# A change to a kernel

A Trainium2 kernel in Tile. Each change is traced through the code before it is run; then its result is given, and at the end why.

## The inputs

From the reference program:

~~~python
D_MODEL = 1024
BATCH = 1
SEQ = 2048
DEPTH = 1
GLA_HEADS = 4
GLA_DV = 96
GLA_DK = 48
GLA_QK = GLA_HEADS * GLA_DK
GLA_WIDTH = GLA_HEADS * GLA_DV
GLA_RANK = 16
GLA_TAU = 16.0
GLA_CHUNK = 64
DSA_HEADS = 4
DSA_HEAD_DIM = 64
DSA_WIDTH = DSA_HEADS * DSA_HEAD_DIM
DSA_IDX_HEADS = 8
DSA_IDX_DIM = 32
DSA_TOPK = 256
DSA_QBLOCK = 128
S5_GROUPS = 24
S5_GROUP_CH = 16
S5_STATE = 64
S5_WIDTH = S5_GROUPS * S5_GROUP_CH
D_MIX = GLA_WIDTH + DSA_WIDTH + S5_WIDTH
IN_SIZES = (GLA_QK, GLA_QK, GLA_WIDTH, GLA_RANK, GLA_WIDTH,
            DSA_WIDTH, DSA_WIDTH, DSA_WIDTH, DSA_IDX_HEADS * DSA_IDX_DIM, DSA_IDX_DIM, DSA_IDX_HEADS,
            S5_WIDTH)
D_IN = 2616
MOE_GROUPS = 4
MOE_EXPERTS_PER_GROUP = 8
MOE_EXPERTS = MOE_GROUPS * MOE_EXPERTS_PER_GROUP
MOE_TOPK = 2
MOE_HIDDEN = 512
MOE_BLOCK = 128
RMS_EPS = 1e-6
kernel_name = 'hybrid_gla_dsa_s5_hier_moe_block'
~~~

## The kernel

This version passes the check below. Parts that the changes do not touch are left out, as marked.

~~~python
import math
from statistics import NormalDist
from contextlib import ExitStack
import concourse.bass as bass
import concourse.tile as tile
from concourse import mybir
F32 = mybir.dt.float32
F32R = mybir.dt.float32r
BF = mybir.dt.bfloat16
I32 = mybir.dt.int32
U32 = mybir.dt.uint32
AF = mybir.ActivationFunctionType
# ... lines 13 to 16 left out
P = 128
T = 2048
D = 1024
KD = D // P
NB = T // P
# ... lines 22 to 31 left out
def body(tc, x, c, ada_w, ada_b, norm1_g, w_in, gla_gate_w, gla_gate_b, gla_norm_g, dsa_norm_g,
         s5_a_re, s5_a_im, s5_log_step, s5_b_re, s5_b_im, s5_c_re, s5_c_im, s5_d, s5_glu_w,
         s5_glu_b, s5_norm_g, w_out, norm2_g, router_grp_w, router_grp_b, router_exp_w,
# ... lines 35 to 38 left out
    V, S, G, TE = nc.vector, nc.scalar, nc.gpsimd, nc.tensor
    con = es.enter_context(tc.tile_pool(name="con", bufs=1))
    dr = es.enter_context(tc.tile_pool(name="dr", bufs=1, space=DRAM))
# ... lines 42 to 56 left out
    ident = con.tile([P, P], F32, name="ident")
    V.tensor_scalar(ident, jmp, 0.0, None, op0=OP.is_equal)
    ones = con.tile([P, P], F32, name="ones")
    V.memset(ones, 1.0)
    mod_d = dr.tile([4, D], F32, name="mod_d")
# ... lines 62 to 70 left out
    S.activation(th, cc, AF.Tanh, scale=0.5)
# ... lines 72 to 91 left out
    def modulate_sum(u, pool):
        cs = slice(2 * D + u * 256, 2 * D + u * 256 + 256)
# ... lines 94 to 101 left out
    def modulate_row(u, acc, pool, pr):
        r, c = u // 4, u % 4
        for k in range(2):
            TE.matmul(pr, ones[:, 0:1], acc[:, k], start=(k == 0), stop=(k == 1))
        ab = pool.tile([1, 256], F32, name="ab", bufs=1)
        nc.sync.dma_start(ab, ada_b[0:1, 2 * D + u * 256:2 * D + u * 256 + 256])
        V.scalar_tensor_tensor(ab, pr, 1.0 if r == 2 else 0.0, ab, op0=OP.add, op1=OP.add)
        nc.sync.dma_start(mod_d[r:r + 1, c * 256:c * 256 + 256], ab)
# ... lines 110 to 125 left out
    mask_d = dr.tile([NB, P, T], BF, name="mask_d")
    score_d = dr.tile([NB, P, T], F32, name="score_d")
    wsrc = w_in[0].rearrange("(k p) f -> p k f", p=P)
    def split(dst_hi, dst_lo, src):
        S.activation(dst_hi, src, AF.Copy)
        V.tensor_sub(dst_lo, src, dst_hi.bitcast(F32))
    def mm3(ps, st, mv, k, last, first=0):
        TE.matmul(ps, st[0], mv[0], start=(k == first), stop=False)
        TE.matmul(ps, st[0], mv[1], start=False, stop=False)
        TE.matmul(ps, st[1], mv[0], start=False, stop=(k == last))
    def load_split(stage, dst, segs, n, off=0, tag="wstage", bufs=2, eng=None):
        kn = KD * P // max(n, P) // (2 if n % P else 1)
        kn = 1 << (kn.bit_length() - 1)
        for k0 in range(0, KD, kn):
# ... lines 140 to 144 left out
            S.activation(d[0], w, AF.Copy)
# ... lines 146 to 149 left out
    def tok_weights(job, w2, stage, **kw):
        off, segs = 0, []
        for src, n, _, _ in job:
            segs.append((wsrc[:, :, src:src + n], off))
            off += n
        load_split(stage, w2, segs, off, **kw)
    def tok_block(job, b, xh, xl, w2, pool, ps):
        N = sum(n for _, n, _, _ in job)
        for k in range(KD):
            mm3(ps[:, :N], (xh(k), xl(k)), (w2[0][:, k, :N], w2[1][:, k, :N]), k, KD - 1)
        ot = pool.tile([P, 512], F32, name="ot", bufs=2)
        off = 0
        for _, n, dst, c0 in job:
            o, p_ = ot[:, off:off + n], ps[:, off:off + n]
            if dst is r_d:
                S.activation(o, p_, AF.Tanh, scale=0.5)
                V.scalar_tensor_tensor(o, o, 1.0, p_, op0=OP.add, op1=OP.mult)
            else:
                S.activation(o, p_, AF.Copy)
            nc.sync.dma_start(dst[b * P:(b + 1) * P, c0:c0 + n], o)
            off += n
    fail = con.tile([P, NB], F32, name="fail")
# ... lines 172 to 176 left out
    smu = con.tile([P, NB], F32, name="smu")
    ssq = con.tile([P, NB], F32, name="ssq")
# ... lines 179 to 187 left out
    iwa = ts_.tile([P, NB, 8], F32, name="iwa")
    iws = ts_.tile([P, NB, 8], F32, name="iws")
    GS, RLB = 2, 3
    def scores(b, iqs, i):
# ... lines 192 to 194 left out
        for g0 in range(0, len(segs), GS):
            for h in range(8):
                for j, (s0, sl) in enumerate(segs[g0:g0 + GS]):
# ... lines 198 to 200 left out
                    S.activation(rl[:, :sl], pi[:, :sl], AF.Relu, scale=iwa[:, b, h:h + 1])
# ... lines 202 to 204 left out
        jq = ts_.tile([P, T // 4], BF, name="jq")
        for fn, acc in ((AF.Square, ssq), (AF.Copy, smu)):
# ... lines 207 to 212 left out
    for h in range(4):
        for j in range(4):
            V.tensor_copy(zs[:, j // 2, h, j], ident[:, h * 32:(h + 1) * 32])
# ... lines 216 to 218 left out
    for j in range(2):
        V.tensor_copy(selk[:, j * 64:(j + 1) * 64], ident[0:64, 0:64])
# ... lines 221 to 231 left out
    def sweep1(ch):
# ... lines 233 to 235 left out
        jk = s1.tile([P, D], BF, name="jk", bufs=1)
        for i in range(2):
            xi = s1.tile([P, D], F32, name="xi", bufs=3)
            nc.sync.dma_start(xi, x[0, t0 + i * P:t0 + (i + 1) * P])
            S.activation(jk, xi, AF.Square, accum_out=ss[:, i:i + 1])
            xs.append(xi)
        V.tensor_scalar(ss, ss, 1.0 / D, EPS, op0=OP.mult, op1=OP.add)
# ... lines 243 to 247 left out
        for k0 in range(0, KD, 4):
            ht = s1.tile([P, KD * P], F32, name="ht", tag="ht").rearrange("p (k c) -> p k c", c=C1)
            for k in range(k0, k0 + 4):
                pt = s1p.tile([P, 2, C1], F32, name="pt", tag="pt", bufs=2)[:, 0]
                for i in range(2):
                    TE.transpose(pt[:, i * P:(i + 1) * P], xs[i][:, k * P:(k + 1) * P], ident)
                S.activation(ht[:, k - k0], pt, AF.Identity, scale=gain[:, k:k + 1], bias=modc[:, 0, k:k + 1])
# ... lines 255 to 258 left out
        for m in (2, 0, 1):
# ... lines 260 to 263 left out
            if m < 2:
                qh = s1.tile([P, 2, C1], F32R, name="qh", bufs=1)
                split(qh[:, 0], qh[:, 1], pp)
                for h in range(0, 4, 2):
# ... lines 268 to 271 left out
                    if h:
                        S.activation(iqs[:, m * 4 + h:m * 4 + h + 2], pq, AF.Copy)
                    else:
                        V.tensor_copy(iqs[:, m * 4 + h:m * 4 + h + 2], pq)
            else:
# ... lines 277 to 282 left out
                S.activation(lr, pp[32:48], AF.Copy)
# ... lines 284 to 287 left out
                for i in range(2):
                    TE.transpose(pw[:, i], iw[:, i * P:(i + 1) * P], ident[0:8, 0:8])
                S.activation(iwa[:, ch * 2:ch * 2 + 2], pw, AF.Abs, scale=1.0 / 16.0)
# ... lines 291 to 302 left out
    if stop == "score":
        for b in range(2, NB):
# ... lines 305 to 310 left out
    with tc.tile_pool(name="gg", bufs=1, side="right") as gg, \
# ... lines 312 to 335 left out
        S.activation(ta, ta, AF.Exp, scale=-1.0)
        S.activation(ta, ta, AF.Ln, bias=1.0)
# ... lines 338 to 351 left out
    with tc.tile_pool(name="s5a", bufs=1, side="right") as s5, \
# ... lines 353 to 378 left out
        x1, x2, q, z, den, t1 = s24("x1"), s24("x2"), s24("q"), s24("z"), s24("den"), s24("t1")
        nat = s5.tile([NG, 7, 2, NS], F32, name="nat", bufs=1)
        V.tensor_scalar(x1, ar, dt, None, op0=OP.mult)
        V.tensor_scalar(x2, ai, dt, None, op0=OP.mult)
        def sincos(ang, mul):
# ... lines 384 to 392 left out
            S.activation(co, z, AF.Sin, scale=0.5)
# ... lines 394 to 396 left out
        exp_(t1, x1, [NG, NS])
# ... lines 398 to 414 left out
        V.tensor_scalar(t1, x1, float(LC), None, op0=OP.mult)
# ... lines 416 to 421 left out
        for i in range(7):
            TE.transpose(ptp[:, i], nat[:, i].rearrange("g a n -> g (a n)"), ident[0:NG, 0:NG])
# ... lines 424 to 460 left out
        for j, X in enumerate((X0, X1)):
            pt = s5p.tile([P, 3 * P], F32, name="pct", tag="a", bufs=2)
            for a in range(3):
                TE.transpose(pt[:, a * P:(a + 1) * P], cn[:, a, j], ident)
# ... lines 465 to 491 left out
    h2_d = dr.tile([T + 1, D], F32, name="h2_d")
    yp_d = dr.tile([T + 1, D], F32, name="yp_d")
    iota32 = con.tile([P, NE], F32, name="iota32")
    G.iota(iota32, pattern=[[1, NE]], base=0, channel_multiplier=0, allow_small_or_imprecise_dtypes=True)
    tokc = con.tile([P, NB], F32, name="tokc")
    G.iota(tokc, pattern=[[P, NB]], base=0, channel_multiplier=1, allow_small_or_imprecise_dtypes=True)
    with tc.tile_pool(name="ini", bufs=1, side="right") as ini:
# ... lines 499 to 502 left out
        z0 = ini.tile([1, D], F32, name="z0")
# ... lines 504 to 507 left out
    fp = p2x.enter_context(tc.tile_pool(name="fp", bufs=1))
    fpp = p2x.enter_context(tc.tile_pool(name="fpp", bufs=1, space=PSUM))
    WB = 3
    def sweep2(job):
# ... lines 512 to 515 left out
        elif job[1] is dqk_d:
            load_split(fp, w2, [(wsrc[:, :, job[0]:job[0] + 512], 0)], 512, bufs=WB)
        else:
# ... lines 519 to 521 left out
            for k0 in range(0, KD, 2):
                for j in range(2):
                    S.activation(wv[j][:, k0:k0 + 2, :, 48:], zz[:, k0:k0 + 2], AF.Copy)
# ... lines 525 to 528 left out
                S.activation(d[0], w, AF.Copy)
                G.tensor_sub(d[1], w, d[0].bitcast(F32))
        for ch in range(T // C1):
            t0 = ch * C1
            xx = [[], []]
            for k0 in range(0, KD, 4):
                xr = fp.tile([P, 4, C1], F32, name="xr", tag="xr", bufs=4)
                nc.sync.dma_start(xr, hT_d[k0:k0 + 4, :, t0:t0 + C1].rearrange("k p t -> p k t"))
                for j in range(2):
                    xx[j].append(fp.tile([P, 4, C1], F32R, name=f"xx{j}", bufs=3))
                S.activation(xx[0][-1], xr, AF.Copy)
                G.tensor_sub(xx[1][-1], xr, xx[0][-1].bitcast(F32))
            if feat:
                ft = fp.tile([P, 4, C1], F32, name="ft", tag="xr", bufs=4)
                for m in range(4):
# ... lines 544 to 547 left out
                    S.activation(ft[:, m], pp, AF.Copy)
# ... lines 549 to 556 left out
    tk = tkx.enter_context(tc.tile_pool(name="tk", bufs=1, side="right"))
    scr_len = [7 * P, 26 * P, 42 * P, 58 * P]
    def select(g):
# ... lines 560 to 565 left out
        mu, sq = smu[:, blks[0]:blks[0] + n_b], ssq[:, blks[0]:blks[0] + n_b]
# ... lines 567 to 582 left out
        V.tensor_mul(mu, mu, w)
        V.tensor_mul(sq, sq, w)
        V.tensor_mul(f, mu, mu)
# ... lines 586 to 589 left out
        V.scalar_tensor_tensor(lb, sd, -5.0, mu, op0=OP.mult, op1=OP.add)
        V.scalar_tensor_tensor(hb, sd, 7.0, mu, op0=OP.mult, op1=OP.add)
        V.tensor_mul(f, sd, zc)
        V.tensor_add(t, mu, f)
# ... lines 594 to 598 left out
        for it in range(NIT):
            V.tensor_scalar(nt, t, -1.0, None, op0=OP.mult)
            na = n_b // 2
            for n, b in enumerate(blks):
                nk = (b + 1) * P
                if n < na:
                    j1 = tk.tile([P, T], BF, name="j1", bufs=1)
                    S.activation(j1[:, :nk], scr_ap(b), AF.Sign, bias=nt[:, n:n + 1], accum_out=cnt[:, n:n + 1])
                else:
                    j2 = tk.tile([P, T], BF, name="j2", bufs=1)
# ... lines 609 to 662 left out
        for n, b in enumerate(blks):
            nk = (b + 1) * P
            mk = tk.tile([P, T], BF, name="mk", bufs=3)
            V.tensor_scalar(mk[:, :nk], scr_ap(b), ntau[:, n:n + 1], -BIG, op0=OP.is_lt, op1=OP.mult)
            nc.sync.dma_start(mask_d[b, :, :nk], mk[:, :nk])
# ... lines 668 to 677 left out
    if stop == "topk":
        for b in range(2, NB):
# ... lines 680 to 688 left out
    with tc.tile_pool(name="fb", bufs=1) as fb, tc.tile_pool(name="fbp", bufs=1, space=PSUM) as fbp:
        pf = fbp.tile([P, NB], F32, name="pf")
        TE.matmul(pf, ones, fail, start=True, stop=True)
        fl = fb.tile([P, NB + 1], F32, name="fl")
        V.tensor_scalar(fl[:, 0:NB], pf, 0.5, None, op0=OP.is_gt)
        V.tensor_reduce(fl[:, NB:NB + 1], fl[:, 0:NB], op=OP.max, axis=AX)
        fi = fb.tile([P, NB + 1], I32, name="fi")
        V.tensor_copy(fi, fl)
        _, (nf,) = nc.values_load_multi_w_load_instructions(fi[0:1, NB:NB + 1], min_val=0, max_val=1)
        with tc.For_i(0, nf, 1):
            for b in range(2, NB):
                nk = (b + 1) * P
                _, (fv,) = nc.values_load_multi_w_load_instructions(fi[0:1, b:b + 1], min_val=0, max_val=1)
                with tc.If(fv > 0):
# ... lines 703 to 711 left out
                    mk = fb.tile([P, T], BF, name="mkf")
                    V.tensor_scalar(mk[:, :nk], cur[:, :nk], -2.0e38, -BIG, op0=OP.is_gt, op1=OP.mult)
                    nc.sync.dma_start(mask_d[b, :, :nk], mk[:, :nk])
# ... lines 715 to 718 left out
    gt2r = con2.tile([P, D], F32, name="gt2r")
# ... lines 720 to 725 left out
    with tc.tile_pool(name="s5", bufs=2) as s5:
        ud = u_d.rearrange("(h n i) c -> n h i c", h=2, i=LC)
        yd = y_d.rearrange("(h n i) c -> n h i c", h=2, i=LC)
        for gb in range(NG // GB):
# ... lines 730 to 732 left out
            for h in range(2):
                u0 = s5.tile([P, LC, GB * GC], F32, name="u0", bufs=1)
                nc.sync.dma_start(u0, ud[:, h, :, gc])
                S.activation(un[:, h].rearrange("p g j c -> p j g c"),
                             u0.rearrange("p j (g c) -> p j g c", g=GB), AF.Copy)
            va, vb, za, zb = [s5.tile([P, GB, LC, GC], F32, name=f"{n_}", bufs=1 if n_ < "w" else 2)
                              for n_ in ("va", "vb", "za", "zb")]
            for k in range(LC):
                for dst, f0, s0, f1, s1_, sub, slot, pw_ in (
                        (va, B0, 1, B1, 1, False, LC - 1 - k, k), (vb, B0, 1, B1, -1, True, LC - 1 - k, k),
                        (za, X0, 1, X1, -1, True, k, k + 1), (zb, X1, 1, X0, 1, False, k, k + 1)):
                    E_ = G if dst is va or dst is vb else V
                    t4 = s5.tile([P, GB, GC], F32, name="t4g" if E_ is G else "t4v")
                    pr_, pi_ = pa[:, pw_, gs], pb[:, pw_, gs]
                    if dst is vb:
# ... lines 748 to 766 left out
            for g in range(GB):
                pt = s5p.tile([P, 2, P], F32, name="pvt", tag="a", bufs=4)
                TE.transpose(pt[:, 0], va[:, g].rearrange("p s c -> p (s c)"), ident)
                TE.transpose(pt[:, 1], vb[:, g].rearrange("p s c -> p (s c)"), ident)
                S.activation(win[:, g], pt, AF.Copy)
# ... lines 772 to 775 left out
            for g in range(GB):
                V.scalar_tensor_tensor(kt[:, g], ident[:, P - GC:], dcol[:, gb * GB + g:gb * GB + g + 1], pk[:, g],
                                       op0=OP.mult, op1=OP.add)
            mk_ = s5.tile([P, GB, LC, GC], F32, name="mk_")
            for i in range(LC):
                pm = s5p.tile([P, GB, GC], F32, name="pm", tag="a", bufs=4)
                TE.matmul(pm, shf[:, i], kt, start=True, stop=True)
                S.activation(mk_[:, :, i], pm, AF.Copy)
            yo = s5.tile([P, 2, LC, GB * GC], F32, name="yo", bufs=1)
            NS_ = 3
            for g0 in range(0, GB, NS_):
# ... lines 787 to 789 left out
                for n in range(NS_):
                    pu = s5p.tile([P, NCK], F32, name="pu", tag="a", bufs=4)
                    for h in range(2):
                        TE.transpose(pu[:, h * P:(h + 1) * P], un[:, h, g0 + n].rearrange("p j c -> p (j c)"), ident)
                    S.activation(ut[:, n], pu, AF.Copy)
# ... lines 795 to 809 left out
                for n in range(NS_):
                    g = g0 + n
                    py = s5p.tile([P, 2, P], F32, name="py", tag="a", bufs=4)
# ... lines 813 to 820 left out
                    S.activation(yo[:, :, :, g * GC:(g + 1) * GC], py.rearrange("p h (i c) -> p h i c", i=LC), AF.Copy)
# ... lines 822 to 831 left out
    dc = dcx.enter_context(tc.tile_pool(name="dc", bufs=1))
# ... lines 833 to 835 left out
    vv = dc.tile([P, NB, HS, 2, 64], F32R, name="vv")
    i2 = dc.tile([P, 64], F32, name="i2")
    V.tensor_copy(i2[0:64], ident[0:64, 0:64])
    V.tensor_copy(i2[64:P], ident[64:P, 64:P])
    dgc = dc.tile([P, 2], F32, name="dgc")
    with nc.allow_non_contiguous_dma(reason="256 numbers"):
        nc.sync.dma_start(dgc, dsa_norm_g[0].rearrange("(k p) -> p k", p=P))
    mixT_d = dr.tile([NB, P, 8, P], F32, name="mixT_d")
    with tc.tile_pool(name="glc", bufs=1) as glc, tc.tile_pool(name="gl", bufs=2) as gl, \
# ... lines 845 to 852 left out
        for q4 in range(NB // 4):
# ... lines 854 to 857 left out
            for i in range(4):
# ... lines 859 to 861 left out
                S.activation(sq, sq, AF.Tanh, scale=math.sqrt(2.0 / math.pi) * 0.044715)
                V.scalar_tensor_tensor(y4[:, i], sq, 1.0, y4[:, i], op0=OP.add, op1=OP.mult)
                pt = glp.tile([P, 4, P], F32, name="pt", tag="a", bufs=4)[:, 0:3]
                for k in range(3):
                    TE.transpose(pt[:, k], y4[:, i, k * P:(k + 1) * P], ident)
                yt = gl.tile([P, 3, P], F32, name="yt")
                S.activation(yt, pt, AF.Copy)
# ... lines 869 to 872 left out
                S.activation(sq, sq, AF.Tanh, scale=0.5)
# ... lines 874 to 877 left out
            mt = gl.tile([P, 4, 3, P], F32, name="mt")
            for i in range(4):
                V.tensor_scalar(o4[:, i], o4[:, i], rs[:, i:i + 1], None, op0=OP.mult)
            for k in range(3):
                pt = glp.tile([P, CH], F32, name="ptk", tag="a", bufs=4)
                for i in range(4):
                    TE.transpose(pt[:, i * P:(i + 1) * P], o4[:, i, k * P:(k + 1) * P], ident)
                S.activation(mt[:, :, k], pt.rearrange("p (b t) -> p b t", b=4), AF.Copy, scale=ngc[:, k:k + 1])
            nc.sync.dma_start(mixT_d[q4 * 4:q4 * 4 + 4, :, 3:6].rearrange("b p k t -> p b k t"), mt)
    with tc.tile_pool(name="gac", bufs=1, side="right") as gac, tc.tile_pool(name="ga", bufs=2, side="right") as ga, \
# ... lines 888 to 901 left out
        def gla_prep(ch):
# ... lines 903 to 913 left out
            S.activation(o.eb, o.enb, AF.Exp, scale=1.0 / 16.0)
            S.activation(o.enb, o.enb, AF.Exp, scale=-1.0 / 16.0)
# ... lines 916 to 923 left out
        def gla_block(o, i):
            bs = slice(i * P, (i + 1) * P)
            pt = gap.tile([P, 2, P], F32, name="pt", tag="a", bufs=2)
            for p_ in range(2):
                TE.transpose(pt[:, p_], o.kd[:, p_, bs], ident)
            kt = ga.tile([P, 2, P], F32, name="kt")
            S.activation(kt, pt, AF.Copy)
# ... lines 931 to 941 left out
            for j in range(2):
                js = slice(j * 64, (j + 1) * 64)
                for p_ in range(2):
                    cur, nxt = Sb[p_][j], Sb[p_][1 - j]
# ... lines 946 to 949 left out
                    for h in range(2):
                        hs = slice(h * 64, (h + 1) * 64)
                        V.scalar_tensor_tensor(nxt[hs, h], cur[hs, h],
# ... lines 953 to 959 left out
        def gla_tail(o, ch):
# ... lines 961 to 967 left out
            mt = ga.tile([P, 2, 3, P], F32, name="mt", bufs=1)
            for k in range(3):
                pt = gap.tile([P, C1], F32, name="ptk", tag="a", bufs=2)
                for i in range(2):
                    TE.transpose(pt[:, i * P:(i + 1) * P], o.rt[:, i, k * P:(k + 1) * P], ident)
                S.activation(mt[:, :, k], pt.rearrange("p (b t) -> p b t", b=2), AF.Copy, scale=gcol[:, k:k + 1])
            nc.sync.dma_start(mixT_d[ch * 2:ch * 2 + 2, :, 0:3].rearrange("b p k t -> p b k t"), mt)
# ... lines 975 to 984 left out
    for ch in range(NCH):
        cs = slice(ch * CH, (ch + 1) * CH)
        for p_ in range(2):
# ... lines 988 to 991 left out
            S.activation(KH[:, p_ * 2:p_ * 2 + 2, cs], kd, AF.Copy)
# ... lines 993 to 998 left out
        for b in range(4):
            S.activation(vv[:, ch * 4 + b, :, 0], vr[:, b], AF.Copy)
            G.tensor_sub(vv[:, ch * 4 + b, :, 1], vr[:, b], vv[:, ch * 4 + b, :, 0].bitcast(F32))
    dsx.close()
    if stop == "mix":
        for k in range(6):
            nc.sync.dma_start(dbg["mixT"][k].rearrange("p (b t) -> b p t", t=P), mixT_d[:, :, k])
        dcx.close()
        es.close()
        return
    scat = []
    def route(b0, n, pps):
        pool = con2
        bs = slice(b0, b0 + n)
        def rt(shape, nm, d=F32):
            return pool.tile([P, RB] + shape, d, name=nm, tag="r_" + nm, bufs=1)[:, 0:n]
        def sm(nm):
            return pool.tile([P, RB], F32, name=nm, tag="r_" + nm, bufs=1)[:, 0:n]
        def bc(v, m):
            return v[:, :, None].to_broadcast([P, n, m])
        ls = slice(b0 % (2 * RB), b0 % (2 * RB) + n)
        g4, el = lg[:, ls, 0:4], lg[:, ls, 4:36]
        gm, gp, gi, w1, w2, d1, e1, e2, q1, q2 = [sm(z) for z in
                                                  ("gm", "gp", "gi", "w1", "w2", "d1", "e1", "e2", "q1", "q2")]
        t4, o4 = rt([4], "t4"), rt([4], "o4")
        V.tensor_reduce(gm, g4, op=OP.max, axis=AX)
        V.tensor_sub(t4, g4, bc(gm, 4))
        V.tensor_scalar(o4, t4, 0.0, None, op0=OP.is_equal)
        S.activation(t4, t4, AF.Exp)
        V.tensor_reduce(gp, t4, op=OP.add, axis=AX)
        V.reciprocal(gp, gp)
        V.tensor_scalar(t4, iota32[:, None, 0:4].to_broadcast([P, n, 4]), -9.0, None, op0=OP.add)
        V.tensor_mul(o4, o4, t4)
        V.tensor_reduce(gi, o4, op=OP.min, axis=AX)
        V.tensor_scalar(gi, gi, 9.0, None, op0=OP.add)
        V.tensor_tensor(o4, iota32[:, None, 0:4].to_broadcast([P, n, 4]), bc(gi, 4), op=OP.is_equal)
        V.tensor_scalar(o4, o4, -1.0, BIG, op0=OP.add, op1=OP.mult)
        em = rt([4, 8], "em")
        V.tensor_add(em, el.rearrange("p n (g j) -> p n g j", g=4), o4[:, :, :, None].to_broadcast([P, n, 4, 8]))
        t8 = rt([8], "t8")
        i8 = rt([8], "i8", U32)
        for i in range(n):
            V.max(t8[:, i], em[:, i].rearrange("p g j -> p (g j)"))
            V.max_index(i8[:, i], t8[:, i], em[:, i].rearrange("p g j -> p (g j)"))
        V.tensor_copy(e1, i8[:, :, 0])
        V.tensor_copy(e2, i8[:, :, 1])
        V.tensor_sub(d1, t8[:, :, 1], t8[:, :, 0])
        S.activation(d1, d1, AF.Exp)
        V.tensor_scalar(w1, d1, 1.0, None, op0=OP.add)
        V.reciprocal(w1, w1)
        V.tensor_mul(w1, w1, gp)
        V.tensor_mul(w2, w1, d1)
        O1, O2, pre = rt([NE], "O1"), rt([NE], "O2"), rt([NE], "pre")
        i32b = iota32[:, None, :].to_broadcast([P, n, NE])
        V.tensor_tensor(O1, i32b, bc(e1, NE), op=OP.is_equal)
        V.tensor_tensor(O2, i32b, bc(e2, NE), op=OP.is_equal)
        M2 = rt([NE], "M2")
        V.tensor_add(M2, O1, O2)
        for i in range(n):
            V.tensor_add(cum[:, i + 1], cum[:, i], M2[:, i])
        pq = pps.tile([P, RB, NE], F32, name="pq", bufs=1)[:, 0:n]
        TE.matmul(pq, tri, M2, start=True, stop=False)
        TE.matmul(pq, ones, cum[:, 0:n], start=False, stop=True)
        V.tensor_copy(cum[:, 0], cum[:, n])
        V.tensor_mul(pre, pq, O1)
        V.tensor_reduce(q1, pre, op=OP.add, axis=AX)
        V.tensor_mul(pre, pq, O2)
        V.tensor_reduce(q2, pre, op=OP.add, axis=AX)
        for s_, (ea, eb_, qa, qb, wa) in enumerate(((e1, e2, q1, q2, w1), (e2, e1, q2, q1, w2))):
            pay = rt([TW], f"pay{s_}")
            ix = rt([1], f"ix{s_}", I32)
            V.memset(pay, 0.0)
            V.tensor_copy(pay[:, :, 0], tokc[:, bs])
            V.tensor_copy(pay[:, :, 1], eb_)
            V.tensor_copy(pay[:, :, 2], qb)
            V.tensor_copy(pay[:, :, 3], wa)
            V.scalar_tensor_tensor(ix[:, :, 0], ea, float(T), qa, op0=OP.mult, op1=OP.add)
            for i in range(n):
                st = G.indirect_dma_start(out=tab_d, out_offset=bass.IndirectOffsetOnAxis(ap=ix[:, i, 0:1], axis=0),
                                          in_=pay[:, i], in_offset=None)
                for o in scat:
# ... lines 1080 to 1100 stand in the diff
                    V.memset(mk[:, :nks[i]], 0.0)
                    V.tensor_copy(mk[:, nks[i] - P:nks[i]], caus)
                mks.append(mk)
                qd = da.tile([P, 2, 2, P], F32, name="qd", bufs=2)
                for z in range(2):
                    for e in range(2):
# ... lines 1107 to 1129 stand in the diff
                    pr = da.tile([P, T], F32, name="pr", bufs=4)
                    mx = da.tile([P, 4], F32, name="mx", bufs=4)
                    for n, s0 in enumerate(range(0, nk, 512)):
                        sl = min(512, nk - s0)
                        ps = dp.tile([P, 512], F32, name="ps", bufs=3)
                        TE.matmul(ps[:, :sl], qs[i][:, e, p_], KH[:, h, s0:s0 + sl], start=True, stop=False)
                        TE.matmul(ps[:, :sl], qs[i][hs, e, p_], KL[hs, p_, s0:s0 + sl], start=False, stop=True)
                        V.tensor_tensor_reduce(out=pr[:, s0:s0 + sl], in0=ps[:, :sl], in1=mks[i][:, s0:s0 + sl],
                                               op0=OP.add, op1=OP.max, scale=1.0, scalar=-3.0e38,
                                               accum_out=mx[:, n:n + 1])
                    nn = (nk + 511) // 512
                    if nn > 1:
                        V.tensor_reduce(mx[:, 0:1], mx[:, 0:nn], op=OP.max, axis=AX)
                    V.tensor_scalar(mx[:, 0:1], mx[:, 0:1], -0.125, None, op0=OP.mult)
# ... lines 1144 to 1149 stand in the diff
                    pt = dp.tile([P, 2, 2, P], F32, name="pt", bufs=3)
                    for k in range(kn):
                        for i in range(2):
                            if k0 + k <= b0 + i:
                                TE.transpose(pt[:, k, i], prs[i][:, (k0 + k) * P:(k0 + k + 1) * P], ident)
                    ph = da.tile([P, 2, 2, P], F32R, name="ph", bufs=3)
                    pl = da.tile([P, 2, 2, P], F32R, name="pl", bufs=3)
                    if k0 == b0:
                        for k in range(2):
                            S.activation(ph[:, k, k:], pt[:, k, k:], AF.Copy)
                            V.tensor_sub(pl[:, k, k:], pt[:, k, k:], ph[:, k, k:].bitcast(F32))
                    else:
                        S.activation(ph, pt, AF.Copy)
                        V.tensor_sub(pl, pt, ph.bitcast(F32))
                    for k in range(kn):
                        kt = k0 + k
                        i0 = max(0, kt - b0)
                        st = vv[:, kt, h].rearrange("p z d -> p (z d)")
                        TE.matmul(po[:, i0:], st, ph[:, k, i0:], start=(kt == 0), stop=False, skip_group_check=True)
                        TE.matmul(po[:, i0:], st, pl[:, k, i0:], start=False, stop=(kt == b0 + 1),
                                  skip_group_check=True)
                oT = da.tile([P, 2, P], F32, name="oT")
                S.activation(oT, po, AF.Copy)
                for i in range(2):
                    TE.matmul(pf[:, i, h], oT[:, i], i2, start=True, stop=True)
            V.reciprocal(sm, sm)
            on = da.tile([P, 2, HS, 64], F32, name="on")
            V.tensor_mul(on, pf, sm[:, :, :, None].to_broadcast([P, 2, HS, 64]))
            ss = da.tile([P, 2], F32, name="ss")
            onf = on.rearrange("p i h d -> p i (h d)")
            jk = da.tile([P, 256], BF, name="jk", bufs=1)
            for i in range(2):
# ... lines 1182 to 1197 stand in the diff
            nc.sync.dma_start(dbg["mixT"][k].rearrange("p (b t) -> b p t", t=P), mixT_d[:, :, k])
        wox.close()
        es.close()
        return
    lg = con2.tile([P, 2 * RB, 40], F32, name="lg")
    msq = con2.tile([P, NB], F32, name="msq")
# ... lines 1204 to 1209 stand in the diff
        gt1r, g2r, s2r = [ac.tile([P, D], F32, name=z) for z in ("gt1r", "g2r", "s2r")]
        nc.sync.dma_start(gt2r, mod_d[3:4].to_broadcast([P, D]))
        nc.sync.dma_start(gt1r, mod_d[0:1].to_broadcast([P, D]))
        nc.sync.dma_start(s2r, mod_d[1:2].to_broadcast([P, D]))
        nc.sync.dma_start(g2r, mod_d[2:3].to_broadcast([P, D]))
        g2n = a2.tile([P, D], F32, name="g2n", tag="xb")
        nc.sync.dma_start(g2n, norm2_g[0:1].to_broadcast([P, D]))
        V.tensor_mul(g2r, g2r, g2n)
        wr = ac.tile([P, KD, 36], F32, name="wr")
        rb = ac.tile([P, 36], F32, name="rb")
        with nc.allow_non_contiguous_dma(reason="narrow"):
            nc.sync.dma_start(wr[:, :, 0:4], router_grp_w[0].rearrange("(k p) f -> p k f", p=P))
            nc.sync.dma_start(wr[:, :, 4:36], router_exp_w[0].rearrange("(k p) f -> p k f", p=P))
            nc.sync.dma_start(rb[:, 0:4], router_grp_b[0:1].to_broadcast([P, 4]))
            nc.sync.dma_start(rb[:, 4:36], router_exp_b[0:1].to_broadcast([P, 32]))
        def out_tail(b, x1):
            hT = a2.tile([P, KD, P], F32, name="hT", bufs=1)
            for k0 in range(0, KD, 4):
                pt = ap_.tile([P, 4, P], F32, name="pt", bufs=2)
                for k in range(4):
                    TE.transpose(pt[:, k], x1[:, (k0 + k) * P:(k0 + k + 1) * P], ident)
                S.activation(hT[:, k0:k0 + 4], pt, AF.Copy)
            pl = ap_.tile([P, 36], F32, name="pl", bufs=1)
            for k in range(KD):
                TE.matmul(pl, hT[:, k], wr[:, k], start=(k == 0), stop=(k == KD - 1))
            V.tensor_add(lg[:, b % (2 * RB), 0:36], pl, rb)
            if b in RLAST and stop != "x1":
                route(b - RLAST[b] + 1, RLAST[b], ap_)
        prev = None
        for b in range(NB):
            nk = (b + 1) * P
            mf = a2.tile([P, KD, P], F32, name="mf", tag="mf")
            nc.sync.dma_start(mf, mixT_d[b])
            xb = a2.tile([P, D], F32, name="xb", tag="xb")
            nc.sync.dma_start(xb, x[0, b * P:nk])
            mh = a2.tile([P, KD, P], F32R, name="mh")
            ml = a2.tile([P, KD, P], F32R, name="ml")
            S.activation(mh, mf, AF.Copy)
            G.tensor_sub(ml, mf, mh.bitcast(F32))
            x1 = a2.tile([P, D], F32, name="x1")
            for c in range(2):
                cs = slice(c * 512, (c + 1) * 512)
                pw = ap_.tile([P, 512], F32, name="pw", bufs=3)
                for k in range(KD):
                    mm3(pw, (mh[:, k], ml[:, k]), (wo[0][:, k, cs], wo[1][:, k, cs]), k, KD - 1)
                V.tensor_mul(x1[:, cs], pw, gt1r[:, cs])
            if prev is not None:
                out_tail(*prev)
            V.tensor_add(x1, x1, xb)
            nc.sync.dma_start(yp_d[b * P:nk], x1)
            jk = a2.tile([P, D], BF, name="jk", bufs=1)
            S.activation(jk, x1, AF.Square, accum_out=msq[:, b:b + 1])
            V.tensor_scalar(msq[:, b:b + 1], msq[:, b:b + 1], 1.0 / D, EPS, op0=OP.mult, op1=OP.add)
            rs = rsqrt_(a2, msq[:, b:b + 1], 1, "rsx")
            xn = a2.tile([P, D], F32, name="xn")
            V.scalar_tensor_tensor(xn, x1, rs, g2r, op0=OP.mult, op1=OP.mult)
            G.tensor_add(xn, xn, s2r)
            nc.sync.dma_start(h2_d[b * P:nk], xn)
            prev = (b, xn)
        out_tail(*prev)
    wox.close()
    if stop == "x1":
        nc.sync.dma_start(dbg["h2"], h2_d[0:T])
        nc.sync.dma_start(dbg["yp"], yp_d[0:T])
        es.close()
        return
    CAPR = [240] + [208] * 3 + [192] * 2 + [176] * 3 + [160] * 5 + [144] * 4 + [128] * 14
    CAP = [CAPR[p // 2] if p % 2 == 0 else CAPR[31 - p // 2] for p in range(NE)]
    oflat = out[0]
    mo = es.enter_context(tc.tile_pool(name="mo", bufs=1))
    rkr = mo.tile([P, NE], F32, name="rkr")
    cpr = mo.tile([P, NE], F32, name="cpr")
    ordi = mo.tile([1, NE], I32, name="ordi")
    fgr = mo.tile([P, D], F32, name="fgr")
    nc.sync.dma_start(fgr, final_norm_g.rearrange("(o d) -> o d", o=1).to_broadcast([P, D]))
    it_d = dr.tile([NE * 16, 4], I32, name="it_d")
    anyi = mo.tile([1, 1], I32, name="anyi")
    rk = mo
    with tc.tile_pool(name="rkp", bufs=1, space=PSUM) as rkp:
        pc = rkp.tile([P, NE], F32, name="pc")
# ... lines 1290 to 1292 left out
        i32 = ident[0:NE, 0:NE]
# ... lines 1294 to 1322 left out
        TE.matmul(p4, oh, cc2, start=True, stop=True)
# ... lines 1324 to 1377 left out
    def gather(C, pl, ix):
# ... lines 1379 to 1381 left out
        for j in range(nb):
            xg = mx_.tile([P, D], F32, name="xg", bufs=4)
            G.indirect_dma_start(out=xg[:n], out_offset=None, in_=h2_d[:, :],
                                 in_offset=bass.IndirectOffsetOnAxis(ap=ix[:n, 0, j:j + 1], axis=0))
            xgs.append(xg)
        return n, nb, pl, ix, xgs
    def transpose(C, st, odd):
        n, nb, pl, ix, xgs = st
        xT = mx_.tile([P, KD, 2, C], F32R, name="xT", tag=f"xT{odd}", bufs=1, padded_shape=[P, KD, 2, CM[odd]])
        def part(j, k0):
            js = slice(j * n, j * n + n)
            pt = mps_.tile([P, 4, P], F32, name="pt", bufs=2)
            for k in range(4):
                TE.transpose(pt[:, k, :n], xgs[j][:n, (k0 + k) * P:(k0 + k + 1) * P], ident[:n, :n])
            S.activation(xT[:, k0:k0 + 4, 0, js], pt[:, :, :n], AF.Copy)
            V.tensor_sub(xT[:, k0:k0 + 4, 1, js], pt[:, :, :n], xT[:, k0:k0 + 4, 0, js].bitcast(F32))
        return xT, [lambda j=j, k0=k0: part(j, k0) for j in range(nb) for k0 in range(0, KD, 4)]
    def weights(e, q0):
        pcs = []
        for q in range(q0, q0 + 2):
# ... lines 1402 to 1404 left out
            for i in range(2):
# ... lines 1406 to 1411 left out
                S.activation(wh, w, AF.Copy)
                (V if (q * 2 + i) % 12 in (0, 2, 3, 5, 6, 8, 9, 11) else G).tensor_sub(wl, w, wh.bitcast(F32))
                pcs.append((wh, wl))
        return pcs
    def gate_up(C, xT, wp, c):
        hid = mx_.tile([P, 2, 2, C], F32R, name="hid", tag=f"hid{c}", bufs=2 - c, padded_shape=[P, 2, 2, CM[0]])
        if C <= P:
# ... lines 1419 to 1427 left out
            def rest():
                pt = mps_.tile([P, 2, P], F32, name="pt", bufs=2, padded_shape=[P, 4, P])
                for m in range(2):
                    TE.transpose(pt[:, m, :C], sg[:C, m * P:(m + 1) * P], ident[:C, :C])
                S.activation(hid[:, 0], pt[:, :, :C], AF.Copy)
# ... lines 1433 to 1435 left out
        for a in range(2):
# ... lines 1437 to 1448 left out
            for m in range(2):
                S.activation(ga_[:, m], pgs[m][:, 1], AF.Copy)
                V.tensor_add(ga_[:, m], ga_[:, m], pgs[m][:, 0])
            gas.append(ga_)
        S.activation(gas[0], gas[0], AF.Silu)
        V.tensor_mul(gas[0], gas[0], gas[1])
        S.activation(hid[:, 0], gas[0], AF.Copy)
        V.tensor_sub(hid[:, 1], gas[0], hid[:, 0].bitcast(F32))
        return hid, lambda: None
    def down(st, hid, wp):
        n, nb, pl, ix, xgs = st
        parts = []
        for j in range(nb):
            part = mx_.tile([P, D], F32, name="part", bufs=PB)
            G.indirect_dma_start(out=part[:n], out_offset=None, in_=yp_d[:, :],
                                 in_offset=bass.IndirectOffsetOnAxis(ap=ix[:n, 0, j:j + 1], axis=0))
            parts.append(part)
# ... lines 1466 to 1482 left out
    def finish(st, parts):
# ... lines 1484 to 1486 left out
        for j, part in enumerate(parts):
            jk = mx_.tile([P, D], F32, name="jk", tag="ot", bufs=OB)
            S.activation(jk[:n], part[:n], AF.Square, accum_out=sx[:n, j:j + 1])
        V.tensor_scalar(sx, sx, 1.0 / D, EPS, op0=OP.mult, op1=OP.add)
        rs = rsqrt_(mx_, sx, 2, "rsf")
        for j, part in enumerate(parts):
            ot = mx_.tile([P, D], F32, name="ot", tag="ot", bufs=OB)
# ... lines 1494 to 1497 left out
    def ahead(r):
        if r < NE:
            pl, ix, r0 = pls[r]
            sts.append(gather(CAP[r], pl[:, r - r0], ix[:, :, r - r0]))
# ... lines 1502 to 1505 left out
    def load(r):
        es_.append(nc.sync.value_load(ordi[0:1, r:r + 1], min_val=0, max_val=NE - 1))
# ... lines 1508 to 1514 left out
    es_.append(nc.sync.value_load(ordi[0:1, 0:1], min_val=0, max_val=NE - 1))
# ... lines 1516 to 1553 left out
    with tc.For_i(0, na, 1) as it:
# ... lines 1555 to 1557 left out
        with tc.If(fv > 0):
# ... lines 1559 to 1573 left out
            for c in range(2):
                h_, rest = gate_up(P, xT, weights(e, c * 2), c)
                rest()
                hid.append(h_)
            finish(*down(st, hid, weights(e, 4)))
    es.close()
_INS = ['x', 'c', 'ada_w', 'ada_b', 'norm1_g', 'w_in', 'gla_gate_w', 'gla_gate_b', 'gla_norm_g',
        'dsa_norm_g', 's5_a_re', 's5_a_im', 's5_log_step', 's5_b_re', 's5_b_im', 's5_c_re', 's5_c_im',
        's5_d', 's5_glu_w', 's5_glu_b', 's5_norm_g', 'w_out', 'norm2_g', 'router_grp_w', 'router_grp_b',
        'router_exp_w', 'router_exp_b', 'exp_w_gate', 'exp_w_up', 'exp_w_down', 'final_norm_g']
_OUTS = [((1, T, D), 'float32')]
def kernel(**inputs):
# ... lines 1586 to 1590 left out
    for name in _INS:
        a = _np.ascontiguousarray(inputs[name])
        arrays[f"in_{name}_dram"] = a
        args.append(nc.dram_tensor(f"in_{name}_dram", a.shape, mybir.dt.from_np(a.dtype),
                                   kind="ExternalInput").ap())
    for i, (shape, dtype) in enumerate(_OUTS):
        args.append(nc.dram_tensor(f"out_{i}_dram", shape, mybir.dt.from_np(_np.dtype(dtype)),
# ... lines 1598 to 1602 left out
~~~

## The check

Each version is built for the chip and then run in the instruction-level simulator with its race detector on. The run must end, and the outputs must be finite and agree with the reference within bounds. A version can fail by a data race, a semaphore race, a deadlock, NaN or inf, wrong values, a read of memory that it has not written, or a refusal by the build. The simulator fills memory that was never written with NaN and refuses most reads of bytes that still belong to an earlier tile. Tile gives a tile its slot at its first write; tiles of one tag take their slots in the order in which the code first writes them, while other ready work may be reordered; a deadlock over slots is found when the kernel is built.

## Change 1, to the kernel above

~~~diff
--- before.py
+++ after.py
@@ -1080,21 +1080,23 @@
                     tc.declare_no_dep(st.ins, o.ins, reason="other rows of the lists")
                 tc.add_manual_dep(st.ins, tab0.ins.name, DATA, reason="after the empty lists")
                 scat.append(st)
-    MODU = (0, 0, 1, 4, 7, 10, 13, 16)
+    HPREP, HTAIL, MKB = 1, 0, 4
     mu, macc = 0, None
     wox = ExitStack()
     wop = wox.enter_context(tc.tile_pool(name="wop", bufs=1, side="right"))
     wor = []
-    for k in (0, 1, 2, 5, 6, 7, 3, 4):
-        wor.append(wop.tile([P, D], F32, name=f"wor{k}"))
-        nc.sync.dma_start(wor[-1], w_out[0, k * P:(k + 1) * P])
+    WOK = (0, 1, 2, 5, 6, 7, 3, 4)
+    NWP = 5
+    def wo_row(pool, k, **kw):
+        wor.append(pool.tile([P, D], F32, name=f"wor{k}", **kw))
+        nc.sync.dma_start(wor[-1], w_out[0, WOK[k] * P:(WOK[k] + 1) * P])
     with tc.tile_pool(name="da", bufs=2) as da, tc.tile_pool(name="dp", bufs=1, space=PSUM) as dp:
-        for b0 in range(0, NB, 2):
+        def dsa_prep(b0):
             nks = [(b0 + 1) * P, (b0 + 2) * P]
             qs, mks = [], []
             for i in range(2):
                 b = b0 + i
-                mk = da.tile([P, T], BF, name="mk")
+                mk = da.tile([P, T], BF, name="mk", bufs=MKB)
                 if b >= 2:
                     nc.sync.dma_start(mk[:, :nks[i]], mask_d[b, :, :nks[i]])
                 else:
@@ -1107,23 +1109,41 @@
                         nc.sync.dma_start(qd[z * 64:(z + 1) * 64, e],
                                           dqk_d[0:2, e * 64:(e + 1) * 64, b * P:nks[i]].rearrange("s d t -> d s t"))
                 qh = da.tile([P, 2, 2, P], F32R, name="qh", bufs=1)
-                Q = da.tile([P, 2, 2, P], F32R, name="Q")
+                Q = da.tile([P, 2, 2, P], F32R, name="Q", bufs=4)
                 S.activation(qh, qd, AF.Copy)
                 for e in range(2):
                     h_, l_ = slice(e * 64, (e + 1) * 64), slice((1 - e) * 64, (2 - e) * 64)
                     S.activation(Q[h_, e], qd[h_, e], AF.Copy)
                     G.tensor_sub(Q[l_, e], qd[l_, e], qh[l_, e].bitcast(F32))
                 qs.append(Q)
+            return mks, qs
+        def dsa_tail(b0, onf):
+            mt = da.tile([P, 2, 2, P], F32, name="mt")
+            pt = dp.tile([P, 2, 2, P], F32, name="pt", bufs=3)
+            for i in range(2):
+                for k in range(2):
+                    TE.transpose(pt[:, k, i], onf[:, i, k * P:(k + 1) * P], ident)
+            for k in range(2):
+                S.activation(mt[:, :, k], pt[:, k], AF.Copy, scale=dgc[:, k:k + 1])
+            nc.sync.dma_start(mixT_d[b0:b0 + 2, :, 6:8].rearrange("b p k t -> p b k t"), mt)
+        prev, nxt = None, dsa_prep(0)
+        for b0 in range(0, NB, 2):
+            nks = [(b0 + 1) * P, (b0 + 2) * P]
+            mks, qs = nxt
             sm = da.tile([P, 2, HS], F32, name="sm")
             pf = dp.tile([P, 2, HS, 64], F32, name="pf", bufs=1)
             for h in range(HS):
                 e, p_ = h % 2, h // 2
                 hs = slice(e * 64, (e + 1) * 64)
                 prs = []
-                if macc is not None:
+                if h == HPREP and b0 + 2 < NB:
+                    nxt = dsa_prep(b0 + 2)
+                if h == 3 and b0 and len(wor) < NWP:
+                    wo_row(wop, len(wor))
+                if h % 2 == 0 and macc is not None:
                     modulate_row(mu, macc, da, dp.tile([P, 512], F32, name="ps", bufs=3)[0:1, 0:256])
                     mu, macc = mu + 1, None
-                if mu < min(16, MODU[b0 // 2] + h):
+                if h % 2 == 0 and b0 >= 2 and mu < 16:
                     macc = modulate_sum(mu, da)
                 for i in range(2):
                     nk = nks[i]
@@ -1144,6 +1164,8 @@
                     S.activation(pr[:, :nk], pr[:, :nk], AF.Exp, bias=mx[:, 0:1], scale=0.125,
                                  accum_out=sm[:, i, h:h + 1])
                     prs.append(pr)
+                if h == HTAIL and prev is not None:
+                    dsa_tail(*prev)
                 po = dp.tile([P, 2, P], F32, name="po", bufs=1)
                 for k0 in range(0, b0 + 2, 2):
                     kn = 2
@@ -1182,16 +1204,10 @@
                 S.activation(jk, onf[:, i], AF.Square, accum_out=ss[:, i:i + 1])
             V.tensor_scalar(ss, ss, 1.0 / 256, EPS, op0=OP.mult, op1=OP.add)
             rs = rsqrt_(da, ss, 2, "rsd")
-            mt = da.tile([P, 2, 2, P], F32, name="mt")
-            pt = dp.tile([P, 2, 2, P], F32, name="pt", bufs=3)
             for i in range(2):
                 V.tensor_scalar(onf[:, i], onf[:, i], rs[:, i:i + 1], None, op0=OP.mult)
-                for k in range(2):
-                    TE.transpose(pt[:, k, i], onf[:, i, k * P:(k + 1) * P], ident)
-            for k in range(2):
-                S.activation(mt[:, :, k], pt[:, k], AF.Copy, scale=dgc[:, k:k + 1])
-            nc.sync.dma_start(mixT_d[b0:b0 + 2, :, 6:8].rearrange("b p k t -> p b k t"), mt)
-        modulate_row(mu, macc, da, dp.tile([P, 512], F32, name="ps", bufs=3)[0:1, 0:256]) if macc is not None else 0
+            prev = (b0, onf)
+        dsa_tail(*prev)
     dcx.close()
     if stop == "dsa":
         for k in range(8):
@@ -1204,6 +1220,8 @@
     with tc.tile_pool(name="a2c", bufs=1) as ac, tc.tile_pool(name="a2", bufs=2) as a2, \
             tc.tile_pool(name="a2p", bufs=1, space=PSUM) as ap_:
         wo = [ac.tile([P, KD, D], F32R, name=f"wo{j}") for j in range(2)]
+        for k in range(NWP, KD):
+            wo_row(a2, k, tag="x1" if k % 2 else "xn")
         for k in range(KD):
             S.activation(wo[0][:, k], wor[k], AF.Copy)
             (G if k in (2, 5) else V).tensor_sub(wo[1][:, k], wor[k], wo[0][:, k].bitcast(F32))
~~~

### Trace

1. The diff, hunk by hunk.
   - Hunk 1: `MODU` goes, `HPREP, HTAIL, MKB = 1, 0, 4` comes. The eight `wor` loads become `wo_row`, with order `WOK` and `NWP = 5`. The block's head becomes `dsa_prep(b0)`, and `mk` gets 4 slots.
   - Hunk 2: `Q` gets 4 slots. `dsa_tail` is new (tags `mt`, `pt`). Prep runs at h == 1, a `wor` row loads at h == 3, and the conditions for `modulate_row` and `modulate_sum` change.
   - Hunk 3: `dsa_tail(*prev)` runs at h == 0.
   - Hunk 4: the inline tail goes, and so does the `modulate_row` after the loop. A last `dsa_tail(*prev)` is added.
   - Hunk 5: rows 5 to 7 load into `a2` under tags `x1` and `xn`.

2. Slots of `mk` and `Q`. Does early preparation run out? `dsa_prep(0)` takes slots 0 and 1 of each. At b0 = 0, h = 1, `dsa_prep(2)` takes 2 and 3 while block 0 is still in use. At b0 = 2, h = 1, `dsa_prep(4)` needs 0 and 1, whose last readers are block 0's heads, all issued in the previous trip. At b0 = 12, h = 1, `dsa_prep(14)` follows the same rule, and at b0 = 14 the guard `b0 + 2 < NB` gives 16 < 16, false. No slot waits for a later reader. `qd` (2) and `qh` (1) are read only inside prep, so their reuse depends on earlier copies and subtractions.

3. Names in the new functions. `mks, qs = nxt` is unpacked at the top of the trip, before h == 1 rebinds `nxt`, so the heads keep their own block. Inside `dsa_prep`, `b`, `nks`, `e` and `h_` are local. `mask_d` and `dqk_d` were written in earlier phases, and Tile orders the moved reads behind those writes.

4. Space. `mk` is 2048 x 2 = 4096 bytes per partition, so two more slots add 8192. `Q` is 2 x 2 x 128 x 4 = 2048, so two more add 4096. Sum: 12288. `wop` loses three rows of 1024 x 4 = 4096, also 12288. The net during this phase is 0. Rows 5 to 7 borrow existing tags of shape `[P, D]` F32, so `a2` does not grow. The slots of `dp` keep their counts.

5. The delayed tail. Is `onf` still alive? `on` comes from `da` with two slots. The trip at b0 writes it at the end, and `dsa_tail` reads it at h == 0 of the next trip, before that trip's own `on` is first written. `pt` is written by four transposes of [128, 128], filling `[P, 2, 2, P]` F32 = 2048 bytes, one bank. Each `S.activation` reads `pt[:, k]`, both i written. It takes one of three `pt` slots between the scores and the head's own transposes, and earlier `pt` readers are issued already. The last block is covered by `dsa_tail(*prev)` with b0 = 14, so `mixT_d[..., 6:8]` is complete for blocks 0 to 15.

6. The `wor` rows. At h == 3, b0 = 2, 4, 6, 8, 10 load positions 0, 1, 2, 3, 4. At b0 = 12 the length is 5 and the test fails. In the next phase positions 5, 6, 7 map through `WOK` to 7, 3, 4. The old order (0, 1, 2, 5, 6, 7, 3, 4) puts 7, 3, 4 there as well. Tag `x1` holds rows 5 and 7 in two slots, `xn` holds row 6. All are read by the `wo` split before the block loop writes `x1`. The values match.

7. The modulation units. `modulate_row` has r = u // 4 and c = u % 4 and writes `mod_d[r:r + 1, c * 256:c * 256 + 256]`. Four rows of 1024 need u = 0 to 15. Does the new schedule reach 16? `HS` is not printed as a constant, but `onf` flattens (h d) with d = 64 and its square goes into a 256-wide `jk`, so HS = 4.
   - b0 = 0: `b0 >= 2` is false, `macc` stays None, mu = 0.
   - b0 = 2, h = 0: no row; sum(0). h = 2: row(0), mu = 1; sum(1).
   - b0 = 4, h = 0: row(1), mu = 2; sum(2). h = 2: row(2), mu = 3; sum(3).
   - b0 = 8: h = 0 gives row(5), sum(6); h = 2 gives row(6), sum(7).
   - b0 = 14: h = 0 gives row(11), mu = 12, sum(12); h = 2 gives row(12), mu = 13, sum(13).

   Seven trips with two units each give 14 sums, u = 0 to 13, and 13 rows, u = 0 to 12.

8. Is the rest done elsewhere? The old code reached 16 through `MODU` and drained a pending accumulator with the line after the loop, which hunk 4 deletes. The text from there to the loads is printed: `dcx.close()`, the debug exits, `lg`, `msq`, the pools and the `wo` split. None calls `modulate_row`. This phase starts with `mu, macc = 0, None`, so all sixteen units belong to it, and the passing code performs them here. Units 13, 14 and 15 are never stored: r = 3, c = 1, 2, 3, which is `mod_d[3, 256:1024]`. Sum 13 is computed and dropped.

9. Who reads those bytes? `nc.sync.dma_start(gt2r, mod_d[3:4].to_broadcast([P, D]))` reads the whole of row 3. Rows 0 to 2 are units 0 to 11, complete, so `gt1r`, `s2r` and `g2r` are sound. `gt2r` gets 256 good columns and 768 that no instruction wrote. A dependency cannot supply missing data. The simulator fills unwritten memory with NaN, so the source of those columns, in row 3 of `mod_d`, is NaN. The lines that consume `gt2r` are left out; it is allocated in `con2` beside the expert phase and, as the fourth modulation row, can only scale the expert output added into `yp_d` rows, from which `finish` makes the output.

10. Could the h and mu gating hang or race? The accumulator is used in order, one pending at a time, and `ps` is a rotating tag with its readers issued. Nothing there stops the run.

11. Weighing. Slots, space, the delayed tail and the weight rows close. The missing units 13 to 15 are certain on every schedule. The read is a DMA of a DRAM tile that is partly written, so the likely first sign is NaN carried from `mod_d` through `gt2r` to the output; a report as a read of unwritten memory is the second possibility. The forecast is NaN.

Verdict before the run: it produces NaN or inf (chance of passing: 3 in 100).

### Result

The version produced NaN or inf.

~~~text
NonfiniteError: mod_d_66 has 98304 nan elements, 75%
~~~

## Trying a fix

Steps 7 to 9 found this fault. `mod_d_66` is the modulation tensor; the message's 98304 is 128 x 768, the unwritten columns 256 to 1023 of row 3 in the `gt2r` broadcast, and 75% is 768 of 1024. A repair must supply two more sums and a store of the last pending sum.

~~~diff
--- before.py
+++ after.py
@@ -1144,5 +1144,5 @@
                     modulate_row(mu, macc, da, dp.tile([P, 512], F32, name="ps", bufs=3)[0:1, 0:256])
                     mu, macc = mu + 1, None
-                if h % 2 == 0 and b0 >= 2 and mu < 16:
+                if h % 2 == 0 and mu < 16:
                     macc = modulate_sum(mu, da)
                 for i in range(2):
@@ -1208,4 +1208,5 @@
                 V.tensor_scalar(onf[:, i], onf[:, i], rs[:, i:i + 1], None, op0=OP.mult)
             prev = (b0, onf)
+        modulate_row(mu, macc, da, dp.tile([P, 512], F32, name="ps", bufs=3)[0:1, 0:256])
         dsa_tail(*prev)
     dcx.close()
~~~

Eight trips with two sums each give units 0 to 15. At b0 = 14, h = 2 row 14 is stored and sum 15 is made; the call after the loop stores row 15, so `mod_d` is complete. No tag or slot count changes, and the passing kernel already ran sums in block 0. The remaining risk is a fault in the early preparation, delayed tail or borrowed `x1` and `xn` slots that the NaN hid, which the trace makes unlikely. Chance of passing: 91 in 100.

The patched version passed the check.

By the code, 16 sums are now made and the last is stored after the loop, and the run shows that this passes; the patched version was not run on a chip. The patch cures the fault: sixteen units now fill `mod_d`. Neither hunk was tested alone. It gives up a first block without sums. Sums and their stores at more heads of late blocks, with `b0 >= 2` kept, would also do by the code, if the last pending sum is stored too. Sums alone would not: `modulate_row` must run before the next sum replaces `macc`.

## Why change 1 failed

The rule comes from the code: `modulate_row` is the only printed writer of `mod_d`, so sixteen units must be both summed and stored. Before the change `MODU` ensured this: sum 15 was made at b0 = 12, h = 3, and stored at b0 = 14, h = 0. The call after the loop had nothing left to do; with sums and stores only at even heads it is needed.

A chip would be harmed too (not run): no printed instruction there writes these columns either, so `gt2r` would take whatever the DRAM held.

The trace in hindsight. The trace reached the real cause. Steps 7 and 8 decided it, and step 9 gave the extent. Step 8 is false in "drained a pending accumulator with the line after the loop": under `MODU`, `macc` was None there. Step 11 is false in "the likely first sign is NaN carried from `mod_d` through `gt2r` to the output": the message names `mod_d` itself. Step 9's "can only scale the expert output added into `yp_d` rows" rested on left-out lines. The patched version keeps the four slots, the late tail and the late weight rows and passes, so steps 2 to 6 are borne out in the simulator only. The runs showed no second fault.

To carry over. When a change re-gates side work interleaved in a loop, count its starts and its stores over all trips against the number of pieces needed. A line after the loop that was idle under the old schedule may be the drain that the new one needs.
